# A change to a kernel

A Trainium2 kernel in raw Bass. Each change is traced through the code before it is run; then its result is given, and at the end why.

## The inputs

From the reference program:

~~~python
D_MODEL = 1024
BATCH = 1
SEQ = 256
DEPTH = 2
GRID_W = 64
CTX_LEN = 256
Q_BLOCK = 128
ROPE_BASE = 10000.0
EPS = 1e-6
MLA_HEADS = 8
MLA_NOPE = 64
MLA_ROPE = 32
MLA_QK = MLA_NOPE + MLA_ROPE
MLA_V = 64
MLA_Q_RANK = 384
MLA_KV_RANK = 256
GQA_HEADS = 8
GQA_KV_HEADS = 2
GQA_GROUP = GQA_HEADS // GQA_KV_HEADS
GQA_DIM = 64
FOUR_GROUPS = 4
FOUR_GROUP_DIM = 128
FOUR_WIDTH = FOUR_GROUPS * FOUR_GROUP_DIM
D_FF = 2816
CONV_W = 3
N_BRANCH = 3
KV_COLS = MLA_KV_RANK + MLA_ROPE + 2 * GQA_KV_HEADS * GQA_DIM
Q_COLS = MLA_Q_RANK + GQA_HEADS * GQA_DIM
FOUR_START = KV_COLS + Q_COLS
GATE_START = FOUR_START + FOUR_WIDTH
IN_COLS = GATE_START + N_BRANCH * D_MODEL
A_HEADS = 8
A_HEAD_DIM = 64
A_WIDTH = A_HEADS * A_HEAD_DIM
DILATED_PATTERNS = ((128, 1), (512, 4), (2048, 16))
A_HALF_STEPS = 64
A_BLOCK = 64
REL_BUCKETS = 32
REL_MAX_DISTANCE = 1024
B_HEADS = 4
B_KEY_DIM = 128
B_VAL_DIM = 256
B_K_WIDTH = B_HEADS * B_KEY_DIM
B_V_WIDTH = B_HEADS * B_VAL_DIM
CHUNK = 32
def setup_inputs(seed=0):
    out = dict(first_inputs(seed))
    for name, value in second_inputs(seed + 1).items():
        if name != "x":
            out[name + "_2"] = value
    return out
def setup_inputs(seed=0):
    import zlib
    import numpy as np
    out = dict(_drawn_inputs(seed))
    spreads = {}
    factors = {'ctx': 2.968,
     'b_mod': 3.808,
     'g_norm1': 8.0,
     'g_norm2': 6.056,
     'g_cq': 8.0,
     'g_ckv': 8.0,
     'g_qn_mla': 8.0,
     'g_kn_mla': 8.0,
     'g_qn_gqa': 8.0,
     'g_kn_gqa': 8.0,
     'conv_b': 8.0,
     'gla_gate_up_2': 2.674,
     'gla_gate_bias_2': 7.741,
     'gla_norm_2': 28.764,
     'hgrn_lower_bounds_2': 8.0,
     'hgrn_norm_2': 25.542,
     'rel_bias_2': 8.0}
    for name, (base, spread) in spreads.items():
        noise = np.random.default_rng([zlib.crc32(name.encode()), seed]).standard_normal(out[name].shape)
        drawn = base * np.exp(spread * noise) if base else spread * noise
        out[name] = __import__('jax').numpy.asarray(drawn.astype(out[name].dtype))
    for name, factor in factors.items():
        out[name] = (out[name] * factor).astype(out[name].dtype)
    return out
~~~

## The kernel

This version passes the check below. Parts that the changes do not touch are left out, as marked.

~~~python
from contextlib import ExitStack
import concourse.bass as bass
import numpy as np
from concourse import mybir
F32 = mybir.dt.float32
F32R = mybir.dt.float32r
U32 = mybir.dt.uint32
ALU = mybir.AluOpType
ACT = mybir.ActivationFunctionType
AX = mybir.AxisListType
P = 128
D = 1024
KD = D // P
SEQ = 256
DEPTH = 2
EPS = 1e-6
LN_EPS = 1e-5
HEADS = 8
NOPE, ROPE, MLA_QK, MLA_V = 64, 32, 96, 64
Q_RANK, KV_RANK = 384, 256
GQA_KV, GQA_DIM = 2, 64
AT_CKV, AT_KROPE, AT_KG, AT_VG = 0, 256, 288, 416
AT_CQ, AT_QG, AT_FOUR, AT_GATE = 544, 928, 1440, 1952
KV_COLS = AT_CQ
# ... lines 25 to 30 stand in the diff
MOD_TILES = MOD // P
GRID_W = 64
ROPE_BASE = 10000.0
A_DIM = 64
A_WIDTH = HEADS * A_DIM
B_HEADS, B_KEY, B_VAL = 4, 128, 256
GATE_RANK = 16
MIX = A_WIDTH + B_HEADS * B_VAL
# ... lines 39 to 62 left out
GEMM_BANKS = 4
# ... lines 64 to 75 left out
class Units:
# ... lines 77 to 89 left out
    def reads_now(self, b, back=0):
        n = self.reads[b] - back
        return n if self.loop is None or not self.loop[2][b] else self.loop[0] * self.loop[2][b] + n
# ... lines 93 to 97 left out
    def leave(self, times):
        _, events, per, made, reads = self.loop
# ... lines 100 to 103 left out
class Tally:
    def __init__(self, sem):
        self.sem, self.n, self.loop = sem, 0, None
# ... lines 107 to 114 left out
    def leave(self, times):
        _, per, n = self.loop
# ... lines 117 to 147 left out
def two_block_kernel(nc, a, out):
    ctx = ExitStack()
    with ctx:
        def sb(name, shape, dt=F32):
            return ctx.enter_context(nc.sbuf_tensor(name, shape, dt))
        def sem(name):
            return ctx.enter_context(nc.semaphore(name))
# ... lines 155 to 157 left out
        dft_d = sb("dft_d", [P, 2, P])
# ... lines 159 to 171 left out
        RAW, SPLIT, ACTS, X = (sum(SIZES[:i]) for i in range(4))
# ... lines 173 to 184 left out
        def view(at, *shape):
            return shaped(rows(P, at, int(np.prod(shape))), shape)
        def rounded(name, at, *shape):
            n = int(np.prod(shape))
            assert at + n <= WORK, (at, shape)
            return shaped(nc.alloc_sbuf_tensor_at(name, [P, n], F32R, offset=arena_at + 4 * at)[:, :], shape)
        def parts(name, at, *shape):
            return (rounded(name + "_coarse", at, *shape), rounded(name + "_fine", at + int(np.prod(shape)), *shape))
# ... lines 193 to 217 left out
        proj = view(X + 8192, 4, AT_GATE)
        latkv = view(X + 20096, 2, 512)
        pr, prT = view(X + 18048, 2, 512), view(X + 19072, 2, 512)
        lat_n = view(X + 18048, 2, D)
        o_sb = view(X + 20096, D)
        rope_p = view(X + 19328, 2, HEADS * ROPE)
        squared = [view(X + 21120, 768), view(X + 18816, 512)]
# ... lines 225 to 231 stand in the diff
        sg = view(X + 16384, 3, 512)
        tmp = view(X + 17920, 2, 512)
        y_sum = view(X + 18944, 2, 512)
        mT = view(X, KF, 512)
        mT_parts = (rounded("ffn_mid_coarse", X + KF * 512, KF, 512), rounded("ffn_mid_fine", X, KF, 512))
        conv_a, conv_v = view(X + 2 * KF * 512, 2, 512), view(X + 2 * KF * 512 + 1024, 2, 512)
        gate_b = [view(X + 18432, 2, D), view(X + 2 * KF * 512, 2, D)]
# ... lines 239 to 269 left out
        first_loaded = sem("first_loaded")
        x_loaded, ctx_loaded, loaded = sem("x_loaded"), sem("ctx_loaded"), sem("loaded")
        landed = [sem(f"weights_landed{i}") for i in range(RING)]
        first_landed = [sem(f"first_landed{i}") for i in range(RING, FIRST_MOD)]
        coarse_ready, fine_ready = sem("coarse_ready"), sem("fine_ready")
        gemm_done = sem("gemm_done")
        bank_read = [sem(f"bank_read{i}") for i in range(GEMM_BANKS)]
        dve_done, act_done = sem("dve_done"), sem("act_done")
        banks_cleared = sem("banks_cleared")
        silu_ready, diff_ready, diff_saved = sem("silu_ready"), sem("diff_ready"), sem("diff_saved")
        mid_ready, mid_coarse = sem("mid_ready"), sem("mid_coarse")
        mod_ready, gates_saved, gates_loaded = sem("mod_ready"), sem("gates_saved"), sem("gates_loaded")
        x_done = sem("x_done")
# ... lines 283 to 289 stand in the diff
        scores_done, max_done, exp_done = sem("scores_done"), sem("max_done"), sem("exp_done")
        pT_done, pT_copied, biased = sem("pT_done"), sem("pT_copied"), sem("biased")
        conv_mid, silu_done, m_done = sem("conv_mid"), sem("silu_done"), sem("m_done")
        bias_loaded, up_cleared, up_loaded = sem("bias_loaded"), sem("up_cleared"), sem("up_loaded")
        tri_loaded, ln_loaded, ln_root = sem("tri_loaded"), sem("ln_loaded"), sem("ln_root")
        abs_ready, lng_ready, gate_ready = sem("abs_ready"), sem("lng_ready"), sem("gate_ready")
        d_ready, exps_ready = sem("d_ready"), sem("exps_ready")
        qe_ready, kd_ready, qd_ready = sem("qe_ready"), sem("kd_ready"), sem("qd_ready")
        span2_ready, span3_ready, crossed = sem("span2_ready"), sem("span3_ready"), sem("crossed")
        scan_read, o_sq, y_ready = sem("scan_read"), sem("o_sq"), sem("y_ready")
        f_ready, lb_ready, lb_diff = sem("f_ready"), sem("lb_ready"), sem("lb_diff")
        out_saved = sem("out_saved")
# ... lines 302 to 309 left out
        def _(pe):
# ... lines 311 to 313 left out
            seen = {s: Tally(s) for s in (xn_ready, h_ready, h_even, nrm_ready, gqa_ready, exp_done, pT_copied, biased, m_done,
                                          qe_ready, kd_ready, qd_ready, span2_ready, span3_ready, o_sq, y_ready)}
# ... lines 316 to 320 left out
            def release():
                slot_release.append(("mm", u.made))
            def split_weights(k, n, loads=1):
# ... lines 324 to 326 left out
                slot_release.append(("fine", fine.n))
                return [w[:, p, 0:k * n].rearrange("p (k n) -> p k n", k=k) for w in (w_co, w_fi)]
            def begin():
                b = u.bank()
                if u.loop is not None or u.reads[b] > 1:
                    pe.wait_ge(bank_read[b], u.reads_now(b, 1))
# ... lines 333 to 336 left out
            def evacuated(reads=None):
                for b in range(GEMM_BANKS):
                    if u.reads[b]:
                        pe.wait_ge(bank_read[b], u.reads_now(b) if reads is None else reads[b])
            def seen_next(s, by=1):
                pe.wait_ge(s, seen[s].next(by))
# ... lines 343 to 422 left out
            def first_transposes(pair):
                for b, n in first_copied[2 * pair:2 * pair + 2]:
                    pe.wait_ge(bank_read[b], n)
# ... lines 426 to 432 left out
            def mod_chunk(last=False):
                if mod_copied:
                    pe.wait_ge(bank_read[mod_copied[-1][0]], mod_copied[-1][1])
# ... lines 436 to 440 left out
            def norm(nt, project=False, started=0):
# ... lines 442 to 475 left out
            def mla_transposes(kind, t, src, copied):
                if kind == "k" or t < ROPED_TILES:
                    seen_next(nrm_ready)
                else:
                    for b, n in copied:
                        pe.wait_ge(bank_read[b], n)
# ... lines 482 to 486 left out
            def heads_prep(l):
                tiles = prep_tiles(l)
                def products(kind, t):
# ... lines 490 to 492 left out
                    for half in range(2):
# ... lines 494 to 498 left out
                        copied.append((b, u.reads[b]))
# ... lines 500 to 511 left out
            def attend(l):
# ... lines 513 to 521 left out
                def value(i, kt):
                    br, h = i // 8 % 2, i % 8
                    at = AT_VG + (h // 4) * 64 if br else (AT_CKV if h < 4 else AT_CQ) + (h % 4) * 64
                    return proj[:, kt, at:at + 64]
# ... lines 526 to 530 left out
                heads_loop(16 * items_of(l), score, value, pr, prT, keys_of, exp_done, mod_chunk, MOD_FILLS if l == 0 else (), after)
# ... lines 532 to 570 left out
                end(mm)
            def fourier(l):
                pe.wait_ge(dft_loaded, 16 * (l + 1))
                times = items_of(l) // 2 * FOUR_GROUPS
                copied = []
                for j in range(times + 1):
                    if j < times:
                        s, g = divmod(j, FOUR_GROUPS)
# ... lines 579 to 585 stand in the diff
                    if j >= 1:
                        b, n = copied[j - 1]
# ... lines 588 to 595 stand in the diff
                n = items_of(l) * P
                def gate(pieces):
                    ps = begin()
                    for k, (w, r) in enumerate(pieces):
                        mm = three(ps[:, 0:n], [v[:, r, :] for v in w], [v[:, k, 0:n] for v in hT], k == 0, k == KD - 1)
                        if r == MERGE_ROWS - 1:
                            end(mm)
                    end(mm)
                with pe.Fori(0, KD // 2) as i:
                    enter_loop(i, 12, 14, [3, 4, 3, 4], True)
                    for _ in range(2):
# ... lines 607 to 611 left out
                        for b in range(3):
                            ps = begin()
                            for k in range(4):
                                o, acts = ps[:, 0:n], [v[:, k, 0:n] for v in foT]
# ... lines 616 to 625 left out
            def ffn_up(l):
                n = items_of(l) * P
                def second_normed():
                    seen_next(h_even)
                    seen_next(h_ready)
                def pair(head=False):
                    for first in range(2):
                        w = split_weights(KD, COLS)
                        if head and first == 0 and n > SEQ:
                            accs = [begin() for _ in range(2)]
                            for s in range(n // SEQ):
                                second_normed()
                                for j in range(2):
                                    for k in range(KD):
                                        at = slice(s * SEQ, (s + 1) * SEQ)
# ... lines 641 to 656 left out
            def ffn_down(l):
# ... lines 658 to 660 left out
                with pe.Fori(0, D // WIDE) as i:
                    enter_loop(i, nt, parts_n - 1 + nt, [1] * parts_n, True)
                    k0, accs = 0, []
                    for part, rows in enumerate(DOWN_ROWS):
                        w = split_weights(rows, WIDE)
                        pe.wait_ge(m_done, made + k0 + rows)
                        for t in range(nt):
                            if part == 0:
                                accs.append(begin())
# ... lines 670 to 725 left out
            def scan_scores(d):
# ... lines 727 to 731 left out
                for j, (h, t) in enumerate(tiles):
                    c = h * SEQ + t * P
                    nc.tensor.matmul(ps[:, j * P:(j + 1) * P], e_k[:, c:c + P], e_q[:, c:c + P], start=True, stop=True,
                                     skip_group_check=True)
# ... lines 736 to 757 left out
            def scan_out(V, v, banks, scored):
                evacuated(scored)
                units = GROUP * V // P
                for un in range(units):
# ... lines 762 to 764 left out
                    for t in range(2):
                        for src in range(2):
                            mm = nc.tensor.matmul(ps[:, c0 + t * P:c0 + (t + 1) * P], v[:, src, vcol:vcol + P],
                                                  sT[:, int(src != t), src * GROUP + h, :], start=(src == 0), stop=(src == 1),
                                                  skip_group_check=True)
# ... lines 770 to 874 left out
        def _(act):
# ... lines 876 to 886 left out
            def take():
                b = u.bank()
                act.wait_ge(gemm_done, u.event())
                return b, pb[b]
# ... lines 891 to 894 left out
            def read(ins, b):
                ins.then_inc(bank_read[b], 1)
            def step(ins):
                ins.then_inc(act_done, 1)
                done.next()
            def settle():
                act.wait_ge(act_done, done.now())
            def evacuated():
                for b in range(GEMM_BANKS):
                    if u.reads[b]:
                        act.wait_ge(bank_read[b], u.reads_now(b))
            def seen_next(s, by=1):
                act.wait_ge(s, seen[s].next(by))
# ... lines 908 to 910 left out
            def split(size, loads=1, ahead=0):
# ... lines 912 to 915 left out
                nc.scalar.copy(w_co[:, p, 0:size], raw_w[:, s, 0:size]).then_inc(coarse_ready, 1)
                coarse.next()
            def coarse_of(dst):
                b, ps = take()
                n = dst.shape[1] * dst.shape[2]
                nc.scalar.copy(dst, ps[:, 0:n].rearrange("p (k t) -> p k t", k=dst.shape[1])).then_inc(act_coarse, 1)
# ... lines 922 to 937 left out
            def norm(l, second, nt, updates):
# ... lines 939 to 947 left out
                for t in range(nt):
# ... lines 949 to 960 left out
                    act.wait_ge(bank_read[b], u.reads_now(b))
                    settle()
                    nc.scalar.copy(hT[0][:, 0:4, t * P:(t + 1) * P], affine[:, t % 2, 0:4, :]).then_inc(h_coarse, 1)
# ... lines 964 to 1016 left out
            def gain_columns():
                act.wait_ge(gains_ready, 1)
                for l in range(DEPTH):
# ... lines 1020 to 1026 left out
                    act.wait_ge(bank_read[b], u.reads_now(b))
# ... lines 1028 to 1040 left out
            def heads_prep(l):
                tiles = prep_tiles(l)
                def raw_of(s):
                    kind, t = tiles[s]
                    dst = raw[s % 2]
                    if kind == "q":
                        for half in range(2):
                            b, ps = take()
                            read(nc.scalar.copy(dst[:, half * 384:(half + 1) * 384], ps[:, 0:384]), b)
                            act.wait_ge(bank_read[b], u.reads_now(b))
# ... lines 1051 to 1059 left out
                    kr = proj[:, t, AT_KROPE:AT_KROPE + ROPE].rearrange("p (o d) -> p o d", o=1).to_broadcast([P, HEADS, ROPE])
                    step(nc.scalar.copy(rv[:, :, NOPE:MLA_QK], kr))
                def squares_of(s):
# ... lines 1063 to 1066 left out
                    nc.scalar.activation(squared[1][:, 0:n], proj[:, t, at:at + n], ACT.Square).then_inc(sq_ready, 1)
# ... lines 1068 to 1079 left out
                def turned_mla(kind, t):
                    gain = 2 * int(kind == "k") + int(t < ROPED_TILES)
                    for h0 in range(0, HEADS, 4):
                        dst = kT[:, h0:h0 + 4, t * P:(t + 1) * P] if kind == "k" else qT[t][:, 0, h0:h0 + 4, :]
                        b, ps = take()
                        read(nc.scalar.activation(dst[0:MLA_QK], ps[0:MLA_QK, :].rearrange("p (h t) -> p h t", h=4), ACT.Identity,
                                                  scale=gain_cols[0:MLA_QK, l, gain:gain + 1]), b)
                def turned_gqa(kind, t):
                    def copy(dst, src, rows_of):
                        if t < ROPED_TILES:
                            return nc.scalar.copy(dst, src)
                        gain = 4 + int(kind == "k")
                        return nc.scalar.activation(dst, src, ACT.Identity, scale=gain_cols[rows_of, l, gain:gain + 1])
                    b, ps = take()
                    if kind == "k":
                        read(copy(kT[:, HEADS, t * P:(t + 1) * P], ps[:, 0:P], slice(0, P)), b)
                    else:
                        per = HEADS // GQA_KV
                        for g in range(GQA_KV):
                            rows_of = slice(g * GQA_DIM, (g + 1) * GQA_DIM)
                            m = copy(qT[t][rows_of, 1, g * per:(g + 1) * per, :],
# ... lines 1101 to 1103 left out
                        read(m, b)
# ... lines 1105 to 1115 left out
            def attend(l):
                def after(i):
                    if i % 16 == 15:
                        for half in range(2):
                            coarse_of(oT[0][:, i // 16, 4 * half:4 * half + 4, :])
                heads_loop(16 * items_of(l), pr, prT, lambda i: 512 if i < 32 else 256, None, mod_chunk,
                           MOD_FILLS if l == 0 else (), after, True)
            def heads_loop(heads, p_sb, pT_sb, keys_of, s_in, fill, fills, after, scaled=False):
                made = []
                for i in range(heads + 2):
# ... lines 1126 to 1136 left out
                    if i >= 2:
# ... lines 1138 to 1140 left out
                        if i >= 4:
                            act.wait_ge(gemm_done, made[i - 4])
                        nc.scalar.copy(pT_sb[:, J % 2, 0:nk], pb[6 + J % 2][:, 0:nk]).then_inc(pT_copied, 1)
                    if i in fills:
                        fill()
                    if i >= 2:
                        skip()
                        made.append(u.made)
                        after(i - 2)
            def fourier(l):
                times = items_of(l) // 2 * FOUR_GROUPS
# ... lines 1152 to 1161 stand in the diff
                with act.Fori(0, KD // 2) as i:
                    u.enter(i, 12, 14)
                    ring.enter(i, [4, 3, 4, 3])
                    coarse.enter(i, 4)
                    for f in range(2):
                        split(SLOT, 4)
                        for br in range(3):
                            if br == 2:
                                u.event()
                                split(SLOT, 3)
                            b, ps = take()
                            b1 = (u.turn - 4) % GEMM_BANKS
                            act.wait_ge(bank_read[b1], u.reads_now(b1))
                            read(nc.scalar.activation(sg[:, br, 0:n], ps[:, 0:n], ACT.Sigmoid), b)
# ... lines 1176 to 1184 left out
            def ffn_up(l):
                ns = items_of(l) // 2
                n = items_of(l) * P
                def middle(acc, j, c):
                    b, ps = take()
# ... lines 1190 to 1192 left out
                    return b, u.reads_now(b)
                def pair(f, used):
# ... lines 1195 to 1198 left out
                    for j, (b, v) in enumerate(taps):
                        act.wait_ge(bank_read[b], v)
# ... lines 1201 to 1240 left out
            [ring.next() for _ in range(RING)]
# ... lines 1242 to 1246 left out
            for l in range(DEPTH):
                norm(l, 0, 4, updates)
# ... lines 1249 to 1301 left out
            def scan_norm(banks, scale, bufs=norm_bufs[0]):
                osb, osq, _ = bufs
# ... lines 1304 to 1347 left out
            def log_gate_step(c):
                for d in range(2):
# ... lines 1350 to 1355 left out
                    elif c == 2:
                        settle()
                        nc.scalar.activation(z, z, ACT.Ln, bias=1.0).then_inc(abs_ready, 1)
# ... lines 1359 to 1449 left out
                    features_out(ACT.Sigmoid, input_half(g + 2, C_K))
                    features(ACT.Sigmoid, input_half(g + 2, C_K + 1))
                    log_gates(g + 2)
            out_tail(None)
        @block.vector
        def _(dve):
            u = Units()
            done = Tally(dve_done)
# ... lines 1458 to 1464 stand in the diff
                dve.wait_ge(gemm_done, u.event())
                return b, pb[b]
            def skip(n=1):
                for _ in range(n):
                    u.bank()
                    u.event()
            def read(ins, b):
                ins.then_inc(bank_read[b], 1)
            def step(ins):
                ins.then_inc(dve_done, 1)
                done.next()
            def settle():
                dve.wait_ge(dve_done, done.now())
            def link(ins):
                step(ins)
                settle()
            def evacuated():
                for b in range(GEMM_BANKS):
                    if u.reads[b]:
                        dve.wait_ge(bank_read[b], u.reads_now(b))
            def seen_next(s, by=1):
                dve.wait_ge(s, seen[s].next(by))
            def copy_out(dst, m=P, n=512):
                b, ps = take()
                read(nc.vector.tensor_copy(dst, ps[0:m, 0:n]), b)
            def fine(size):
# ... lines 1491 to 1493 left out
                nc.vector.tensor_tensor(w_fi[:, p, 0:size], raw_w[:, s, 0:size], w_co[:, p, 0:size].bitcast(F32),
                                        ALU.subtract).then_inc(fine_ready, 1)
            def fine_of(acts, k0, k, t0, t):
                b, ps = take()
                seen_next(act_coarse)
                read(nc.vector.tensor_tensor(acts[1][:, k0:k0 + k, t0:t0 + t],
                                             ps[:, 0:k * t].rearrange("p (k t) -> p k t", k=k),
                                             acts[0][:, k0:k0 + k, t0:t0 + t].bitcast(F32), ALU.subtract), b)
            def split_here(parts, src):
                link(nc.vector.tensor_copy(parts[0], src))
                return nc.vector.tensor_tensor(parts[1], src, parts[0].bitcast(F32), ALU.subtract)
            def later():
                b = u.bank()
                return b, u.event(), u.reads_now(b)
# ... lines 1508 to 1510 left out
            def mod_out(unit, l, c, n):
                b, ps = made(unit)
                at = slice(2 * c, 2 * (c + n))
# ... lines 1514 to 1516 left out
                link(nc.vector.tensor_reduce(mod_t[:, l, at, :], strips, AX.X, ALU.add))
                read(nc.vector.tensor_tensor(mod_t[:, l, at, :], mod_t[:, l, at, :], bias, ALU.add), b)
# ... lines 1519 to 1523 left out
            def mod_chunk(units=None, last=False):
                units = units or mod_units(last)
                if filled[0] > FIRST_MOD:
                    mod_out(units[0], *divmod(filled[0] - 1, MOD_CHUNKS), 1)
                if not last:
# ... lines 1529 to 1531 left out
                    read(nc.vector.tensor_copy(mod_row, ps[0:MOD_ROWS, 0:COLS]), b)
            def gains(l, second):
                sec, g = (4, T_G2) if second else (1, T_G1)
                gain = cols[:, 2 * l, g:g + KD].rearrange("p (k s) -> p k s", s=1).to_broadcast([P, KD, 2])
                return nc.vector.scalar_tensor_tensor(out=mod_gain[:, l, second, :, :], in0=mod_t[:, l, sec * KD:(sec + 1) * KD, :],
                                                      scalar=1.0, in1=gain, op0=ALU.add, op1=ALU.mult)
            def xn_of(t):
                nc.vector.tensor_scalar(xn[:, t % 2, :], x_tok[:, t, :], small[:, 8 + t:9 + t], None, ALU.mult).then_inc(xn_ready, 1)
            def norm_begin(t0, t1):
                seen_next(roots_ready)
                link(nc.vector.reciprocal(small[:, 8 + t0:8 + t1], small[:, 4 + t0:4 + t1]))
            def norm(l, second, nt, first=None, started=0):
# ... lines 1544 to 1558 left out
            def norm_out(l, t, second, used, unit=None):
# ... lines 1560 to 1576 left out
                dve.wait_ge(bank_read[b], reads)
                settle()
                at = slice(t * P, (t + 1) * P)
                if second and t % 2 == 0:
                    nc.vector.tensor_copy(hT[0][:, 4:8, at], affine[:, t % 2, 4:8, :]).then_inc(h_half, 1)
# ... lines 1582 to 1585 left out
                nc.vector.tensor_tensor(hT[1][:, :, at], affine[:, t % 2, :, :], hT[0][:, :, at].bitcast(F32),
                                        ALU.subtract).then_inc(h_ready, 1)
# ... lines 1588 to 1620 left out
            def latents(l):
                full = items_of(l)
                used = []
                def turned(t):
# ... lines 1625 to 1643 left out
            def heads_prep(l):
# ... lines 1645 to 1668 left out
                def rotate_gqa(s):
# ... lines 1670 to 1682 left out
                    step(nc.vector.tensor_tensor(ov[:, 0], av[:, 0], bv[:, 1], ALU.subtract))
                    return nc.vector.tensor_tensor(ov[:, 1], av[:, 1], bv[:, 0], ALU.add)
# ... lines 1685 to 1691 left out
                for s, (kind, t) in enumerate(tiles):
# ... lines 1693 to 1713 left out
                    elif kind == "q":
                        src = proj[:, t, AT_QG:AT_QG + HEADS * GQA_DIM]
# ... lines 1716 to 1720 left out
                    else:
                        link(nc.vector.reciprocal(small[:, 64:74], small[:, 16:26]))
# ... lines 1723 to 1725 left out
                        src = keys if roped else proj[:, t, AT_KG:AT_KG + GQA_KV * GQA_DIM].rearrange("p (h d) -> p h d", h=GQA_KV)
# ... lines 1727 to 1731 left out
            def attend(l):
                def after(i):
                    if i % 16 == 15:
                        for half in range(2):
                            fine_of([v[:, i // 16] for v in oT], 4 * half, 4, 0, P)
                heads_loop(16 * items_of(l), lambda i: 512 if i < 32 else 256, lambda i: o_sb[:, i % 16 * 64:i % 16 * 64 + 64], None,
                           mod_chunk, MOD_FILLS if l == 0 else (), after, True)
            def heads_loop(heads, keys_of, dst, bias, fill, fills, after, scaled=False):
                for i in range(heads + 3):
                    if i < heads:
# ... lines 1742 to 1745 left out
                        if bias is not None:
                            if i >= 2:
                                dve.wait_ge(exp_done, J - 2)
                            nc.vector.scalar_tensor_tensor(out=s_sb[:, J % 2, :], in0=src, scalar=A_DIM ** -0.5, in1=bias(i),
                                                           op0=ALU.mult, op1=ALU.add).then_inc(biased, 1)
# ... lines 1751 to 1754 left out
                        if scaled:
                            link(largest)
# ... lines 1757 to 1759 left out
                    if i >= 3:
                        b, ps = take()
                        J = n_max[0] - 3 if i < heads else n_max[0] - (heads + 2 - i)
                        link(nc.vector.reciprocal(small[:, 84 + J % 4:85 + J % 4], small[:, 52 + J % 4:53 + J % 4]))
                        read(nc.vector.tensor_scalar(dst(i - 3), ps[:, 0:64],
                                                     small[:, 84 + J % 4:85 + J % 4], None, ALU.mult), b)
                        after(i - 3)
                    if i in fills:
                        fill()
            def fourier(l):
                times = items_of(l) // 2 * FOUR_GROUPS
                for j in range(times + 1):
                    if j < times:
# ... lines 1773 to 1779 stand in the diff
                    u.enter(i, 12, 14)
                    done.enter(i, 6)
                    coarse.enter(i, 4)
                    for f in range(2):
                        fine(SLOT)
                        sigmoids = []
                        for br in range(3):
                            b = u.bank()
                            u.event()
                            sigmoids.append((b, u.reads_now(b)))
# ... lines 1790 to 1792 left out
                        for br in range(3):
                            b, ps = take()
                            dve.wait_ge(bank_read[sigmoids[br][0]], sigmoids[br][1])
                            dst = tmp[:, br - 1, 0:n] if br else y
                            read(nc.vector.tensor_tensor(dst, sg[:, br, 0:n], ps[:, 0:n], ALU.mult), b)
                            dve.wait_ge(bank_read[b], u.reads_now(b))
                            if br:
                                link(nc.vector.tensor_tensor(y, y, dst, ALU.add))
                        split_here([v[:, bass.ds(i * 2 + f, 1), 0:n] for v in yT],
# ... lines 1802 to 1805 left out
            def add_to_x(use, t, c, s, b, ps, k):
                gates, pieces = gate_b[use], piece[use]
                read(nc.vector.tensor_tensor(pieces[:, k % 2, :], ps[:, 0:WIDE], gates[:, s, bass.ds(c, WIDE)], ALU.mult), b)
                dve.wait_ge(bank_read[b], u.reads_now(b))
                xs = x_tok[:, t, bass.ds(c, WIDE)]
                nc.vector.tensor_tensor(xs, xs, pieces[:, k % 2, :], ALU.add).then_inc(x_done, 1)
                n_x[0] += 1
            def mix_out(l):
                for c in range(D // WIDE):
# ... lines 1815 to 1819 left out
                    for t in range(items_of(l)):
                        b, ps = take()
# ... lines 1822 to 1826 left out
            def ffn_up(l):
                ns = items_of(l) // 2
                n = items_of(l) * P
                def taps(f, acc, j):
                    b, ps = take()
# ... lines 1832 to 1834 left out
                    link(nc.vector.scalar_tensor_tensor(out=a_s[:, :, 1:SEQ], in0=u_s[:, :, 0:SEQ - 1],
                                                        scalar=cols[:, 2 * l, bass.ds(f + T_TAP0, 1)],
                                                        in1=a_s[:, :, 1:SEQ], op0=ALU.mult, op1=ALU.add))
                    read(nc.vector.scalar_tensor_tensor(out=a_s[:, :, 0:SEQ - 1], in0=u_s[:, :, 1:SEQ],
                                                        scalar=cols[:, 2 * l + 1, bass.ds(f + T_TAP2, 1)],
                                                        in1=a_s[:, :, 0:SEQ - 1], op0=ALU.mult, op1=ALU.add), b)
                    return b
                def pair(f):
# ... lines 1843 to 1846 left out
                    for j in range(2):
                        b = taps(f + j + KF, conv_v, j)
                        dve.wait_ge(bank_read[b], u.reads_now(b))
# ... lines 1850 to 1907 left out
            dve.wait_ge(bank_read[b], u.reads_now(b))
# ... lines 1909 to 1920 left out
            dve.wait_ge(bank_read[(u.turn - 1) % GEMM_BANKS], u.reads_now((u.turn - 1) % GEMM_BANKS))
# ... lines 1922 to 1960 left out
            def decays(d, g):
# ... lines 1962 to 1970 left out
                nc.vector.tensor_tensor(lv, rv[:, :, end:end + 1].to_broadcast(shape), rv, ALU.subtract).then_inc(d_ready, 1)
                nc.vector.tensor_tensor(mv, rv, rv[:, :, ref:ref + 1].to_broadcast(shape), ALU.subtract).then_inc(d_ready, 1)
# ... lines 1973 to 1980 left out
                nc.vector.tensor_tensor(far[:, :, 0:8:7], far[:, :, 1:7:5], total[:, :, 1:7:5], ALU.add).then_inc(d_ready, 1)
            def factors(d, scan, q, k):
                run, mid, last, inv, span2, span3 = decay[d]
                dve.wait_ge(exps_ready, 5 * scan + 4)
                nc.vector.tensor_tensor(last, last, k, ALU.mult).then_inc(kd_ready, 1)
# ... lines 1986 to 1988 left out
                nc.vector.tensor_tensor(run, run, q, ALU.mult).then_inc(qd_ready, 1)
# ... lines 1990 to 2007 left out
            def scan_scores(d):
                b, ps = take()
                if masked:
                    dve.wait_ge(bank_read[masked[-1][0]], masked[-1][1])
# ... lines 2012 to 2019 left out
            def norm_roots(root, bufs=norm_bufs[0]):
                dve.wait_ge(bank_read[root[0]], root[1])
                link(nc.vector.reciprocal(bufs[2], bufs[2]))
            def scan_norm(V, f0, gain0, gates, bufs=norm_bufs[0]):
                osb, _, rsd = bufs
# ... lines 2025 to 2048 left out
            def out_tail(l, norm, rest, following):
# ... lines 2050 to 2060 left out
                for t in range(2):
# ... lines 2062 to 2064 left out
                    dve.wait_ge(bank_read[b], u.reads_now(b))
# ... lines 2066 to 2078 left out
                    for at in halves:
                        xs = x_tok[:, t, at]
                        nc.vector.scalar_tensor_tensor(out=xs, in0=xs, scalar=small[:, 82 + t:83 + t], in1=lnb[:, 1, at],
                                                       op0=ALU.mult, op1=ALU.add).then_inc(x_done, 1)
# ... lines 2083 to 2095 left out
            def ab_fill():
                chunk()
                if ab_filled[0] == 3:
                    for d in range(2):
                        seen_next(abs_ready)
                        z = gate_ab[:, d, :, :]
                        nc.vector.scalar_tensor_tensor(out=z, in0=z, scalar=0.0, in1=zt[:, d, :].rearrange("p (h t) -> p h t", h=B_HEADS),
                                                       op0=ALU.min, op1=ALU.subtract).then_inc(lng_ready, 1)
                ab_filled[0] += 1
            def turned_out(i):
# ... lines 2106 to 2110 left out
                dve.wait_ge(bank_read[b], u.reads_now(b))
                split_here([v[:, 0:4, at] for v in y2T], ya).then_inc(y_ready, 1)
# ... lines 2113 to 2154 left out
            nc.vector.tensor_tensor(lbv[:, 0, :], cols[:, 4, T_LB + C_HEADS:T_LB + 2 * C_HEADS], cols[:, 4, T_LB:T_LB + C_HEADS],
                                    ALU.subtract).then_inc(lb_diff, 1)
# ... lines 2157 to 2159 left out
            def forget(g):
                c = c_in[g % 2]
                evacuated()
                for d in range(2):
# ... lines 2164 to 2168 left out
                    nc.vector.tensor_scalar(c[:, C_K + d, :], c[:, C_G + d, :], -1.0, 1.0, ALU.mult, ALU.add).then_inc(f_ready, 1)
# ... lines 2170 to 2222 left out
        def _(pool):
# ... lines 2224 to 2253 left out
            def even_fine(l):
                before, made = 4 + 8 * l, 2 * l
                for j in range(items_of(l) // 2):
                    t = 2 * j
                    at = slice(t * P, (t + 1) * P)
                    pool.wait_ge(h_coarse, before + t + 1)
                    pool.wait_ge(h_half, made + j + 1)
                    nc.gpsimd.tensor_tensor(hT[1][:, :, at], affine[:, 0, :, :], hT[0][:, :, at].bitcast(F32),
                                            ALU.subtract).then_inc(h_even, 1)
            updates = 0
            heads = 0
            for l in range(DEPTH):
# ... lines 2266 to 2292 left out
                pool.dma_start(dft_l, a["c_dft_l"].rearrange("(t p) n -> p t n", p=P)).then_inc(dft_loaded, 16)
# ... lines 2294 to 2312 left out
                def fine(f):
                    nc.gpsimd.tensor_tensor(mid(mT_parts[1], f), mid(mT, f), mid(mT_parts[0], f).bitcast(F32),
                                            ALU.subtract).then_inc(m_done, 1)
# ... lines 2316 to 2342 left out
        def _(sp):
# ... lines 2344 to 2383 left out
            for l in range(DEPTH):
# ... lines 2385 to 2409 left out
                rows = np.cumsum((0,) + DOWN_ROWS).tolist()
# ... lines 2411 to 2431 left out
            for t in range(2):
                for half in range(2):
                    sp.wait_ge(x_done, X_UPDATES + 4 + 2 * t + half + 1)
                    at = slice(half * WIDE, (half + 1) * WIDE)
                    sp.dma_start(out[0, t * P:(t + 1) * P, at], x_tok[:, t, at]).then_inc(out_saved, 16)
            sp.wait_ge(out_saved, 64)
def constants():
    f = np.float32
# ... lines 2440 to 2446 stand in the diff
    def rope(width):
        nf = width // 4
        inv = (f(ROPE_BASE) ** (-np.arange(nf, dtype=f) / f(nf))).astype(f)
        ang = np.concatenate([(tok // GRID_W).astype(f)[:, None] * inv, (tok % GRID_W).astype(f)[:, None] * inv], 1)
        return np.concatenate([np.cos(ang), np.sin(ang)], 1)
    dist = SEQ - 1 - np.arange(DIFFS)
    half, exact = BUCKETS // 2, BUCKETS // 4
    n = np.abs(dist)
    large = exact + (np.log(np.maximum(n, 1) / exact) / np.log(1024 / exact) * (half - exact)).astype(np.int32)
    bucket = np.where(dist > 0, half, 0) + np.where(n < exact, n, np.minimum(large, half - 1))
    onehot = (bucket[None, :] == np.arange(BUCKETS)[:, None])
    count = (n <= 64).astype(int) + (n % 4 == 0) * (n // 4 <= 64) + (n % 16 == 0) * (n // 16 <= 64)
    lncount = np.where(count > 0, np.log(np.maximum(count, 1)), MASKED)
    tri = np.concatenate([lane[:, None] <= lane[None, :], lane[:, None] > lane[None, :]], 1)
    return {
        "c_ident": np.eye(P, dtype=f), "c_dft_l": dft_l.astype(f), "c_dft_d": dft_d.astype(f),
        "c_rope_m": rope(ROPE).astype(f), "c_rope_g": rope(GQA_DIM).astype(f),
        "c_onehot": onehot.astype(f), "c_lncount": np.repeat(lncount[None].astype(f), HEADS, 0),
        "c_tri": tri.astype(np.uint32),
    }
GATE_LOADS = []
for _l in range(DEPTH):
    for _use in range(2):
        GATE_LOADS.append((GATE_LOADS[-1] if GATE_LOADS else 0) + items_of(_l) // 2)
# ... lines 2471 to 2476 left out
def kernel(**inputs):
# ... lines 2478 to 2481 left out
    given = {name: np.ascontiguousarray(inputs[name]) for name in _INS}
# ... lines 2483 to 2489 left out
~~~

## The check

Each version is built for the chip and then run in the instruction-level simulator with its race detector on. The run must end, and the outputs must be finite and agree with the reference within bounds. A version can fail by a data race, a semaphore race, a deadlock, NaN or inf, wrong values, a read of memory that it has not written, or a refusal by the build. The simulator fills memory that was never written with NaN and refuses most reads of bytes that still belong to an earlier tile.

## Change 1, to the kernel above

~~~diff
--- before.py
+++ after.py
@@ -25,6 +25,7 @@
 AT_TAIL = 1792
 LATENTS_DONE = 768 + 512
 FOUR_GROUPS = 4
+WAVES = SEQ // 2 + 1
 D_FF = 2816
 KF = D_FF // P
 MOD = 6 * D
@@ -225,7 +226,8 @@
         turned_gqa_in = view(X + 21888, 512)
         raw = [view(X + 22400, 768), view(X + 18048, 768)]
         rope_t = view(X + 23168, 2, 512)
-        dft_l = view(X + 16000, 2, 512)
+        dft_l = view(X + 16000, 2, 2 * WAVES)
+        waves, odd_waves = view(X + 19072, 2, SEQ), view(X + 19584, 2, WAVES)
         gate_rows = rows(2 * KD, X + 17024, 512)
         foT = parts("fourier_out", X + 20096, 4, 512)
         yT = parts("merged", X + 8192, KD, 512)
@@ -283,7 +285,7 @@
         zeros_ready, gains_ready, tables_ready, gqa_ready = sem("zeros_ready"), sem("gains_ready"), sem("tables_ready"), sem("gqa_ready")
         roots_ready, xn_ready = sem("roots_ready"), sem("xn_ready")
         h_coarse, h_ready, act_coarse = sem("h_coarse"), sem("h_ready"), sem("act_coarse")
-        h_half, h_even = sem("h_half"), sem("h_even")
+        h_half, h_even, odd_ready = sem("h_half"), sem("h_even"), sem("odd_ready")
         ukv_loaded, uq_loaded, dft_loaded = sem("ukv_loaded"), sem("uq_loaded"), sem("dft_loaded")
         raw_ready, sq_ready, ssh_ready = sem("raw_ready"), sem("sq_ready"), sem("ssh_ready")
         rsh_ready, nrm_ready = sem("rsh_ready"), sem("nrm_ready")
@@ -579,7 +581,7 @@
                         ps = begin()
                         b = (u.turn - 1) % GEMM_BANKS
                         for i in range(2):
-                            mm = nc.tensor.matmul(ps[:, :], proj[:, 2 * s + i, AT_FOUR + g * P:AT_FOUR + (g + 1) * P],
+                            mm = nc.tensor.matmul(ps[:, 0:2 * WAVES], proj[:, 2 * s + i, AT_FOUR + g * P:AT_FOUR + (g + 1) * P],
                                                   dft_l[:, i, :], start=(i == 0), stop=(i == 1))
                         end(mm)
                         copied.append((b, u.reads[b]))
@@ -588,8 +590,9 @@
                         pe.wait_ge(bank_read[b], n)
                         ps = begin()
                         for i in range(2):
-                            mm = nc.tensor.matmul(ps[:, 0:SEQ], dft_d[:, i, :], pr[:, (j - 1) % 2, i * SEQ:(i + 1) * SEQ],
-                                                  start=(i == 0), stop=(i == 1))
+                            at = slice(i * WAVES, (i + 1) * WAVES)
+                            mm = nc.tensor.matmul(ps[:, at], dft_d[:, i, :], pr[:, (j - 1) % 2, at], start=True, stop=True,
+                                                  skip_group_check=True)
                         end(mm)
             def merge(l):
                 evacuated()
@@ -1152,10 +1155,10 @@
                 for j in range(times + 1):
                     if j < times:
                         b, ps = take()
-                        read(nc.scalar.copy(pr[:, j % 2, :], ps[:, :]), b)
+                        read(nc.scalar.copy(pr[:, j % 2, 0:2 * WAVES], ps[:, 0:2 * WAVES]), b)
                     if j >= 1:
-                        s, g = divmod(j - 1, FOUR_GROUPS)
-                        coarse_of(foT[0][:, g:g + 1, s * SEQ:(s + 1) * SEQ])
+                        _, ps = take()
+                        nc.scalar.copy(odd_waves[:, (j - 1) % 2, :], ps[:, WAVES:2 * WAVES]).then_inc(odd_ready, 1)
             def merge(l):
                 n = items_of(l) * P
                 act.wait_ge(gates_saved, 16)
@@ -1458,7 +1461,7 @@
             coarse = Tally(coarse_ready)
             slots = [0]
             seen = {s: Tally(s) for s in (roots_ready, sq_ready, rsh_ready, scores_done, exp_done, silu_done, conv_mid,
-                                          h_coarse, h_even, act_coarse, abs_ready, kd_ready, qd_ready)}
+                                          h_coarse, h_even, odd_ready, act_coarse, abs_ready, kd_ready, qd_ready)}
             n_x, n_max, n_bias = [0], [0], [0]
             def take():
                 b = u.bank()
@@ -1773,7 +1776,13 @@
                         skip()
                     if j >= 1:
                         s, g = divmod(j - 1, FOUR_GROUPS)
-                        fine_of(foT, g, 1, s * SEQ, SEQ)
+                        b, ps = take()
+                        y = waves[:, (j - 1) % 2, :]
+                        even, odd = ps[:, 0:WAVES], odd_waves[:, (j - 1) % 2, :]
+                        seen_next(odd_ready)
+                        step(nc.vector.tensor_tensor(y[:, 0:WAVES], even, odd, ALU.add))
+                        link(nc.vector.tensor_tensor(y[:, WAVES:SEQ], even[:, WAVES - 2:0:-1], odd[:, WAVES - 2:0:-1], ALU.subtract))
+                        read(split_here([v[:, g, s * SEQ:(s + 1) * SEQ] for v in foT], y), b)
             def merge(l):
                 n = items_of(l) * P
                 with dve.Fori(0, KD // 2) as i:
@@ -2440,7 +2449,7 @@
     tok = np.arange(SEQ)
     ang = 2 * np.pi * np.outer(tok, tok) / SEQ
     norm = 1.0 / np.sqrt(SEQ * P)
-    dft_l = np.concatenate([np.cos(ang), np.sin(ang)], 1) * norm
+    dft_l = np.concatenate([np.cos(ang)[:, 0:WAVES], np.sin(ang)[:, 0:WAVES]], 1) * norm
     lane = np.arange(P)
     ang = 2 * np.pi * np.outer(lane, lane) / P
     dft_d = np.concatenate([np.cos(ang), -np.sin(ang)], 1)
~~~

### Trace

1. The hunks in order.
 - `WAVES = SEQ // 2 + 1` gives 129.
 - `dft_l` shrinks from 2x512 to 2x258 floats. New views are `waves` (2x256 at X+19072) and `odd_waves` (2x129 at X+19584).
 - A new semaphore `odd_ready` is made.
 - TensorE first product: N goes from 512 to 258.
 - TensorE second product: one accumulated [P,256] result becomes two separate [P,129] results in one bank.
 - ScalarE copies 258 columns to `pr`, then copies the sine half to `odd_waves` in place of `coarse_of`.
 - VectorE counts `odd_ready` and builds `y` in `waves`, then splits it into `foT`.
 - Constants: `dft_l` keeps 129 cosine and 129 sine columns.

2. Space. `dft_l` covers X+16000 to X+16516, inside its old range. `waves` ends at 19072 + 512 = 19584 and `odd_waves` at 19584 + 258 = 19842, below `foT` at 20096. `pr` ends at 19072. Overlapped are `prT` (19072 to 20096), the end of `lat_n`, `rope_p`, part of `squared[1]` and `y_sum` (18944 to 19968). The arena does not grow.

3. Are the overlapped users finished? `prT` is read by TensorE in attention, and both new writers first do `take()`, which waits on `gemm_done` of a later Fourier matmul. Matmuls complete in program order per the Trainium skill's TensorE page, so those reads are done. On the other side, `y_sum` is written in merge after `take()`. TensorE `evacuated()` comes first there and waits for every `bank_read`, including the last split that reads `waves`. That closes both ends. The users of `lat_n` and `rope_p` precede attention; their exact waits lie in left-out lines.

4. Arithmetic. Is the mirrored half right? Even terms satisfy even[256-k] = even[k] and odd ones change sign. `y[:, 0:129]` = even + odd for k = 0..128. `y[:, 129:256]` holds 127 columns, and `WAVES - 2:0:-1` runs 127 down to 1, which is 127 columns: column 129 takes k = 127, column 255 takes k = 1. The old sum was cos part plus (-sin) part, so signs agree. Values hold.

5. Does the second `start=True` harm the first half? The two matmuls write columns 0..128 and 129..257 of one bank. The Trainium skill's PSUM page says a first-matmul flag clears bits over the bank, not data, and nothing accumulates afterwards. 258 fp32 fit a 512-column bank. `pr` slices 0:129 and 129:258 are exactly what ScalarE wrote.

6. Operand legality. Each VectorE `tensor_tensor` takes one PSUM input (`even`) and one SBUF input (`odd`), both starting at partition 0. The step of -1 stays in range (127 to 1). Whether the builder's slicing takes a negative step is not visible in the printed lines; numpy-like indexing suggests it does. The shape under which `c_dft_l` is declared is also left out.

7. Do ScalarE and VectorE meet in one bank? ScalarE reads columns 129:258 and then raises `odd_ready`; VectorE does `seen_next(odd_ready)` before touching `even`. The reads are serialised. `act_coarse` loses one increment and one wait per trip together, so its tally stays level among the printed users.

8. VectorE chain. `step` then `link` puts both `y` halves under `dve_done` before `split_here` copies `y`; its inner `link` covers the coarse part; the last subtract raises `bank_read[b]` once, as `fine_of` did. TensorE merge therefore sees `foT` complete.

9. Is a slot of `odd_waves` free when ScalarE rewrites it? Slot is `(j - 1) % 2`, so trip j overwrites what VectorE read in trip j-2. ScalarE's only wait there is `take()`, on `gemm_done`. Any order must come through TensorE's `begin()`, which waits `bank_read[b]` for the use four units back.
 Units for l = 0, times = 8: j=0 is u0; j=1 is u1, u2; j=2 is u3, u4; j=3 is u5, u6; ... j=6 is u11, u12; j=7 is u13, u14; j=8 is only u15.

10. Middle trip, j=3: slot 0, second product u6. Its bank was last used by u2, the second product of j=1. TensorE waits for VectorE's `bank_read` of u2, raised after the `odd` reads of trip 1 were settled. So trip 3 is ordered. In general u(2j) waits on u(2j-4), which is trip j-2.

11. Last trip, j=8: slot (8-1)%2 = 1, last read by VectorE in trip 6 (slot (6-1)%2 = 1, unit u12). There is no first product, so the second product is u15, not u16. Its bank was last used by u11, a first product whose reader is ScalarE itself (`read(nc.scalar.copy(pr...` ). Does any other wait reach u12? `copied[7]` is u13, read by ScalarE. u14 waited on u10, VectorE's trip 5. u13 waited on u9, read by ScalarE. None waits on the bank of u12; only u16 would.

12. Can ScalarE truly be that far ahead? Trip 7 needs u14, hence VectorE finished with trip 5 only. Trip 8 needs u13's copy and u11's copy, both by ScalarE. So ScalarE may write `odd_waves[:, 1, :]` for trip 8 while VectorE still reads that slot for trip 6. `odd_ready` orders ScalarE before VectorE, not the reverse. The ScalarE function is printed whole in the hunk and has no other wait.

13. Layer 1 repeats it: times = 4, j=4 is u7, whose bank belonged to u3 (ScalarE's read). Slot 1 was read by VectorE in trip 2, u4, and nothing waits on it. `waves` has no such problem, as VectorE alone writes and reads it, and its `link` waits in the trip between cover the earlier reads. `foT` has distinct places per trip.

14. Weighing. Values, space, bank sharing and mirrored indices hold. The odd final trip shifts the bank rotation by one, so the double buffer `odd_waves` loses the order that the other trips get by chance of banks. The missing order exists on every schedule, though the values may still come out right. Less likely faults are a build refusal of the reversed slice or a shape declared elsewhere. The forecast is a data race on `odd_waves`, between ScalarE's write in the last trip and VectorE's reads two trips before, first in layer 0.

Verdict before the run: it fails with a data race (chance of passing: 14 in 100).

### Result

The version failed with a data race.

~~~text
RaceCondition: Single-core race (core 0)
WRITE(region3) without proper synchronization with prior op READ(region3) which is DVE instruction #574, but this WRITE is only synchronized with DVE instructions through #573.
Prior Instruction I-13126 : DVE TensorTensor wait:S[odd_ready]>=6 out=[dt.float32@region3_set+19328:[[24576, 128], [1, 129]]] in=[dt.float32@bank3_set:[[512, 128], [1, 129]], dt.float32@region3_set+19713:[[24576, 128], [1, 129]]] op=AluOpType.add  update:S[dve_done]++1
Current Instruction I-10028 : ACT TensorCopy wait:S[gemm_done]>=270 out=[dt.float32@region3_set+19713:[[24576, 128], [1, 129]]] in=[dt.float32@bank2_set+129:[[512, 128], [1, 129]]]  update:S[odd_ready]++1
~~~

## Trying a fix

Step 11 found it. The earlier READ is trip 6's DVE add of `odd_waves` slot 1 (X+19713, `odd_ready` >= 6, bank3); the WRITE is trip 8's ACT copy from bank2, waiting only on `gemm_done` >= 270. ScalarE must also await trip j-2's `bank_read`.

~~~diff
--- before.py
+++ after.py
@@ -1153,4 +1153,5 @@
             def fourier(l):
                 times = items_of(l) // 2 * FOUR_GROUPS
+                freed = []
                 for j in range(times + 1):
                     if j < times:
@@ -1158,5 +1159,9 @@
                         read(nc.scalar.copy(pr[:, j % 2, 0:2 * WAVES], ps[:, 0:2 * WAVES]), b)
                     if j >= 1:
-                        _, ps = take()
+                        b, ps = take()
+                        freed.append((b, u.reads_now(b)))
+                        if j >= 3:
+                            b, n = freed[j - 3]
+                            act.wait_ge(bank_read[b], n)
                         nc.scalar.copy(odd_waves[:, (j - 1) % 2, :], ps[:, WAVES:2 * WAVES]).then_inc(odd_ready, 1)
             def merge(l):
~~~

Entry `freed[j - 3]` is trip j-2's second product. VectorE raises that `bank_read` only after settling both reads of `odd`, so each slot is free in both layers. No cycle arises, since trip j-2 needs only an earlier `odd_ready`; the bank's next increment follows `begin()` or `evacuated()`. No space is added. The remaining risk is a later fault in left-out users of the overlapped views or in the values, which looks small. Chance of passing: 88 in 100.

The patched version passed the check.

The run confirms that waiting for trip j-2's `bank_read` removes the race and that nothing else fails in either layer; the patched version was not run on a chip. The patch cures the fault. In trips 3 and later, other than the last, TensorE's `begin()` already gives that order, so the new wait adds order in the last trip only. "needs only an earlier `odd_ready`" is false: VectorE's trip j-2 also waits for `gemm_done` and `dve_done`, and neither depends on ScalarE's new wait in trip j.

## Why change 1 failed

An engine may reuse a slot that another engine reads only after the reader has finished with it, shown by a wait on the reader or by a chain of waits through other engines. In most trips `take()` ends such a chain, through `begin()`. In layer 0's last trip the chain reaches VectorE's trip 5 but not trip 6, which read the slot. Before the change, `coarse_of` wrote a distinct place of `foT[0]` in each trip of a layer, so that copy reused no slot from trip to trip. A chip could be harmed: the Trainium skill's overview calls unsynchronised concurrent access to the same memory a real hazard. Harm needs ScalarE to get ahead.

The trace in hindsight. The forecast was right. Step 11 decided it: the last trip's product is "u15, not u16".

Step 2 is false by omission. "Overlapped are `prT`..." leaves out `gate_b[0]` (X+18432 to 20480) and the coarse half of `mT_parts` (X+11264 to 22528). Both also cover the new views, and the orders that protect them lie in left-out lines. Step 3's "That closes both ends" therefore claims too much: it applies the printed waits it cites to `prT` and `y_sum` only.

Steps 9 and 13 rest on `items_of`, whose definition is not printed; the result bears out 8 for layer 0. The layer 1 race of step 13 was not run alone, and the patch covers it with `freed[1]`. The patched version settles step 6's reversed slice and `c_dft_l` shape, and step 4's values, in the simulator.

To carry over. When one engine writes a buffer's slots, another reads them, and their reuse order comes only from waits made for something else, such as the rotation of PSUM banks, trace that order for every reuse, the last trip included. A trip with a missing product shifts which reader the bank wait covers.
